# A change to a kernel

A Trainium2 kernel in Tile. Each change is traced through the code before it is run; then its result is given, and at the end why.

## The inputs

From the reference program:

~~~python
D_MODEL = 1024
BATCH = 1
SEQ = 1024
DEPTH = 1
CONV_CH = D_MODEL // 2
CONV_WIDTH = 31
DA_HEADS = 4
DA_HEAD_DIM = 64
DA_V_DIM = 2 * DA_HEAD_DIM
ATTN_W = DA_HEADS * DA_V_DIM
N_BRANCH = 2
COL_CONV = 2 * CONV_CH
COL_Q = DA_HEADS * 2 * DA_HEAD_DIM
COL_K = DA_HEADS * 2 * DA_HEAD_DIM
COL_V = ATTN_W
COL_GATE = N_BRANCH * D_MODEL
IN_COLS = COL_CONV + COL_Q + COL_K + COL_V + COL_GATE
N_GROUPS = 4
EXPERTS_PER_GROUP = 8
N_EXPERTS = N_GROUPS * EXPERTS_PER_GROUP
TOP_K_IN_GROUP = 2
D_EXPERT = D_MODEL // 2
Q_BLOCK = 128
ROW_BLOCK = 128
EPS = 1e-6
kernel_name = "hybrid_conv_diffattn_hmoe_block"
_drawn_inputs = setup_inputs
def setup_inputs(seed: int = 0) -> dict:
    key = jax.random.key(seed)
    ks = jax.random.split(key, 26)
    f32 = jnp.float32
    def nrm(k, shape, scale):
        return jax.random.normal(k, shape, f32) * scale
    L, D, C = DEPTH, D_MODEL, CONV_CH
    return {
        "x": nrm(ks[0], (BATCH, SEQ, D), 1.0),
        "attn_norm_g": 1.0 + nrm(ks[1], (L, D), 0.05),
        "w_in": nrm(ks[2], (L, D, IN_COLS), D ** -0.5),
        "conv_dw_w": nrm(ks[3], (L, CONV_WIDTH, C), CONV_WIDTH ** -0.5),
        "conv_dw_b": nrm(ks[4], (L, C), 0.02),
        "conv_ln_g": 1.0 + nrm(ks[5], (L, C), 0.05),
        "conv_ln_b": nrm(ks[6], (L, C), 0.02),
        "w_conv_out": nrm(ks[7], (L, C, D), C ** -0.5),
        "q_norm_g": 1.0 + nrm(ks[8], (L, DA_HEAD_DIM), 0.05),
        "k_norm_g": 1.0 + nrm(ks[9], (L, DA_HEAD_DIM), 0.05),
        "lambda_q1": nrm(ks[10], (L, DA_HEAD_DIM), 0.1),
        "lambda_k1": nrm(ks[11], (L, DA_HEAD_DIM), 0.1),
        "lambda_q2": nrm(ks[12], (L, DA_HEAD_DIM), 0.1),
        "lambda_k2": nrm(ks[13], (L, DA_HEAD_DIM), 0.1),
        "subln_g": 1.0 + nrm(ks[14], (L, DA_V_DIM), 0.05),
        "w_attn_out": nrm(ks[15], (L, ATTN_W, D), ATTN_W ** -0.5),
        "w_out": nrm(ks[16], (L, D, D), D ** -0.5),
        "ffn_norm_g": 1.0 + nrm(ks[17], (L, D), 0.05),
        "w_router_group": nrm(ks[18], (L, D, N_GROUPS), D ** -0.5),
        "b_router_group": nrm(ks[19], (L, N_GROUPS), 0.01),
        "w_router_expert": nrm(ks[20], (L, D, N_EXPERTS), D ** -0.5),
        "b_router_expert": nrm(ks[21], (L, N_EXPERTS), 0.01),
        "w_gate_e": nrm(ks[22], (L, N_EXPERTS, D, D_EXPERT), D ** -0.5),
        "w_up_e": nrm(ks[23], (L, N_EXPERTS, D, D_EXPERT), D ** -0.5),
        "w_down_e": nrm(ks[24], (L, N_EXPERTS, D_EXPERT, D), D_EXPERT ** -0.5),
    }
def setup_inputs(seed=0):
    import zlib
    import numpy as np
    out = dict(_drawn_inputs(seed))
    spreads = {}
    factors = {'conv_ln_b': 3.378, 'lambda_q1': 4.68, 'b_router_group': 5.086, 'b_router_expert': 4.785}
    for name, (base, spread) in spreads.items():
        noise = np.random.default_rng([zlib.crc32(name.encode()), seed]).standard_normal(out[name].shape)
        drawn = base * np.exp(spread * noise) if base else spread * noise
        out[name] = __import__('jax').numpy.asarray(drawn.astype(out[name].dtype))
    for name, factor in factors.items():
        out[name] = (out[name] * factor).astype(out[name].dtype)
    return out
~~~

## The kernel

This version passes the check below. Parts that the changes do not touch are left out, as marked.

~~~python
import math
from contextlib import nullcontext
import numpy as np
import concourse.bass as bass
import concourse.tile as tile
from concourse import mybir
from concourse.masks import make_identity
F32 = mybir.dt.float32
F32R = mybir.dt.float32r
BF = mybir.dt.bfloat16
I32 = mybir.dt.int32
U32 = mybir.dt.uint32
AF = mybir.ActivationFunctionType
ALU = mybir.AluOpType
PSUM = bass.MemoryType.PSUM
AX = mybir.AxisListType.X
P = 128
D = 1024
T = 1024
NT = T // P
ND = D // P
H = 4
HD = 64
C = 512
NCB = C // P
KW = 31
E = 32
NG = 4
EG = 8
F = 512
NF = F // P
COLS = 4608
ATT = H * P
CQ, CK, CV, CG0, CG1 = 1024, 1536, 2048, 2560, 3584
EPS = 1e-6
LAM_INIT = 0.8 - 0.6 * math.exp(-0.3 * 0)
NEG = -1.0e30
LW = 8 + E
MAGIC = float(0x5F3759DF)
def row_bcast(ap, n):
    return bass.AP(tensor=ap.tensor, offset=ap.offset, ap=[[0, P], [1, n]])
class Block:
    def __init__(self, tc, ins, outs, dbg=None):
        self.tc, self.nc = tc, tc.nc
        self.i = ins
        self.out = outs[0]
        self.dbg = dbg or {}
        self.groups = {2: (0, 2), 4: (2, 2), 6: (4, 2), 7: (6, 1)}
        self.modeB, self.modeC = 99, 31
        self.loads, self.window, self.rawA, self.rawB, self.rawC, self.nsplit, self.ny, self.ngx = [], 5, 11, 1, 0, 4, 2, 2
    def rsqrt(self, pool, out, ss, w, mul, tag):
        nc = self.nc
        v = pool.tile([P, w], F32, name=tag + "v")
        y = pool.tile([P, w], F32, name=tag + "y")
        t = pool.tile([P, w], F32, name=tag + "t")
        nc.vector.tensor_scalar(v, ss, mul, EPS, op0=ALU.mult, op1=ALU.add)
        nc.vector.tensor_scalar(y.bitcast(I32), v.bitcast(I32), 1, None, op0=ALU.logical_shift_right)
        nc.vector.tensor_scalar(y.bitcast(I32), y.bitcast(I32), -1.0, MAGIC, op0=ALU.mult, op1=ALU.add)
        nc.vector.tensor_scalar(v, v, -0.5, None, op0=ALU.mult)
        for k in range(3):
            if w == 1:
                nc.vector.tensor_scalar(t, y, y, v, op0=ALU.mult, op1=ALU.mult)
            else:
                nc.vector.tensor_tensor(t, y, y, op=ALU.mult)
                nc.vector.tensor_tensor(t, t, v, op=ALU.mult)
            nc.vector.scalar_tensor_tensor(out if k == 2 else y, t, 1.5, y, op0=ALU.add, op1=ALU.mult)
    def rsqrt_g(self, pool, out, ss, w, mul, tag):
        nc = self.nc
        v = pool.tile([P, w], F32, name=tag + "v")
        y = pool.tile([P, w], F32, name=tag + "y")
        t = pool.tile([P, w], F32, name=tag + "t")
        nc.vector.tensor_scalar(v, ss, mul, EPS, op0=ALU.mult, op1=ALU.add)
        nc.vector.tensor_scalar(y.bitcast(I32), v.bitcast(I32), 1, None, op0=ALU.logical_shift_right)
        nc.vector.tensor_scalar(y.bitcast(I32), y.bitcast(I32), -1.0, MAGIC, op0=ALU.mult, op1=ALU.add)
        g = nc.gpsimd
        for k in range(3):
            g.tensor_tensor(t, y, y, op=ALU.mult)
            g.tensor_tensor(t, t, v, op=ALU.mult)
            g.tensor_scalar(t, t, -0.5, 1.5, op0=ALU.mult, op1=ALU.add)
            g.tensor_tensor(out if k == 2 else y, t, y, op=ALU.mult)
    def split(self, hi, lo, src, eng=None):
        self.nc.scalar.activation(hi, src, AF.Copy)
        (eng or self.nc.vector).tensor_tensor(lo, src, hi.bitcast(F32), op=ALU.subtract)
    def mm3(self, ps, lh, ll, rh, rl, first, last):
        mm = self.nc.tensor.matmul
        mm(ps, lhsT=lh, rhs=rh, start=first, stop=False)
        mm(ps, lhsT=lh, rhs=rl, start=False, stop=False)
        mm(ps, lhsT=ll, rhs=rh, start=False, stop=last)
    def dump(self, name, src):
        if name in self.dbg:
            self.nc.sync.dma_start(self.dbg[name], src)
    def consts(self):
        nc = self.nc
        cp = self.cp = self.tc.alloc_tile_pool(name="const", bufs=1, side="left")
        self.ident = cp.tile([P, P], F32, name="ident")
        make_identity(nc, self.ident)
        warm = cp.tile([P, 1], F32, name="warm")
        nc.scalar.activation(warm, self.ident[:, 0:1], AF.Exp)
        self.identb = cp.tile([P, P], BF, name="identb")
        self.cmask = cp.tile([P, P], BF, name="cmask")
        self.vec = cp.tile([P, 32], F32, name="vec")
        self.dw = cp.tile([P, KW, NCB], F32, name="dw")
        self.nlam = cp.tile([P, 1], F32, name="nlam")
# ... lines 104 to 126 left out
    def consts_late(self, pp):
# ... lines 128 to 131 left out
        pv = pp.tile([P, 2, P], F32, name="pt", tag="T", bufs=2)
# ... lines 133 to 149 left out
    def v(self, name, k=0):
        r, n = self.col[name]
        return self.vec[:, r + k:r + k + 1]
    def prep_init(self):
        nc, i, tc = self.nc, self.i, self.tc
        self.hp = tc.alloc_tile_pool(name="hT", bufs=1, side="left", reuse_waits="tile")
        self.hTh = self.hp.tile([P, ND, T], F32R, name="hTh")
        self.hTl = self.hp.tile([P, ND, T], F32R, name="hTl")
        self.xo = tc.alloc_tile_pool(name="xo", bufs=2, side="left", reuse_waits="tile")
        self.xts = self.big("xts", [P, 4, D])
        self.xmisc = self.big("xmisc", [P, 4, D])
        self.gb = self.xmisc[:, 0]
    def big(self, name, shape, dt=F32):
        return self.xo.tile(shape, dt, name=name, tag="big", bufs=2)
    def xload(self, tb):
        xf = self.i["x"].rearrange("o t d -> (o t) d")
        self.nc.sync.dma_start(self.xts[:, tb % 4], xf[tb * P:(tb + 1) * P])
    def prep_a(self, *tbs):
        nc, xp = self.nc, self.xp
        n = len(tbs)
        ss = xp.tile([P, 2], F32, name="ss", bufs=3)[:, :n]
        rr = xp.tile([P, 2], F32, name="rr", bufs=3)[:, :n]
        for u, tb in enumerate(tbs):
            nc.scalar.activation(self.xmisc[:, 1], self.xts[:, tb % 4], AF.Square, accum_out=ss[:, u:u + 1])
        self.rsqrt(xp, rr, ss, n, 1.0 / D, f"xn{n}")
        for u, tb in enumerate(tbs):
            self.xr[tb] = rr[:, u:u + 1]
    def prep_g(self, tb):
        xt = self.xts[:, tb % 4]
        self.xg[tb] = xg = xt if tb else self.xmisc[:, 3]
        self.nc.gpsimd.tensor_tensor(xg, xt, self.gb, op=ALU.mult)
    def prep_s(self, tb):
        c = (tb % 2) * P
        self.dg[tb] = dg = self.xmisc[:, 3, c:c + P] if tb else self.xmisc[:, 2, 7 * P:]
        self.nc.vector.tensor_scalar(dg, self.ident, self.xr[tb], None, op0=ALU.mult)
    def prep_b(self, tb, kk):
        with self.tc.high_priority(1):
            self.prep_b_(tb, kk)
    def prep_b_(self, tb, kk):
        nc = self.nc
        sl = slice(tb * P, (tb + 1) * P)
        pt = self.ps.tile([P, 4, P], F32, name="pt", tag="T", bufs=2)
        for k in range(4):
            nc.tensor.matmul(pt[:, k], lhsT=self.xg[tb][:, (kk + k) * P:(kk + k + 1) * P], rhs=self.dg[tb],
                             start=True, stop=True)
        self.split(self.hTh[:, kk:kk + 4, sl], self.hTl[:, kk:kk + 4, sl], pt)
    def load_split(self, srcs, shape, tag, pool=None, eng=None):
        nc = self.nc
        pool = pool or self.wp
        raw = pool.tile(shape, F32, name="wr" + tag, bufs=3 if tag == "b" else self.rawb)
        for dst, src in srcs(raw):
            (eng or nc.sync).dma_start(dst, src)
        hi = pool.tile(shape, F32R, name="wh" + tag)
        lo = pool.tile(shape, F32R, name="wl" + tag)
        self.split(hi, lo, raw)
        return hi, lo
    def attention(self):
# ... lines 207 to 210 left out
        def wload(h, c):
            k0 = 2 * c
            raw = self.wp.tile([P, 2, 3, P], F32, name="wra", bufs=self.rawb)
            for k in range(2):
                src = bass.AP(tensor=win.tensor, offset=win.offset + (k0 + k) * P * COLS + CQ + h * P,
                              ap=[[COLS, P], [ATT, 3], [1, P]])
                nc.sync.dma_start(raw[:, k], src)
            st[h]["raw"].append(raw)
        def wsplit(h, c, eng=None):
            raw = st[h]["raw"][c]
            hi = self.wp.tile([P, 2, 3, P], F32R, name="wha")
            lo = self.wp.tile([P, 2, 3, P], F32R, name="wla")
            self.split(hi, lo, raw, eng)
            st[h]["W"].append((hi, lo))
        def proj_mm(h, tb, k):
            s = st[h]
            sl = slice(tb * P, (tb + 1) * P)
            if k == 0:
                s["pq"] = self.ps.tile([P, 512], F32, name="pq", tag="mm", bufs=2)
            wh, wl = s["W"][k // 2]
            self.mm3(s["pq"][:, :3 * P], self.hTh[:, k, sl], self.hTl[:, k, sl],
                     wh[:, k % 2].rearrange("p a b -> p (a b)"),
                     wl[:, k % 2].rearrange("p a b -> p (a b)"), k == 0, k == ND - 1)
        def proj_out(h, tb):
            s = st[h]
            pq = s["pq"]
            rq = ap.tile([P, 4, HD], F32, name="rq", bufs=3)
            nc.scalar.activation(rq.rearrange("p a b -> p (a b)"), pq[:, :2 * P], AF.Copy)
            sq = ap.tile([P, 4, HD], F32, name="sqq", bufs=1)
            nc.scalar.activation(sq.rearrange("p a b -> p (a b)"), pq[:, :2 * P], AF.Square)
            vv = ap.tile([P, P], F32, name="vv", bufs=13)
            nc.scalar.activation(vv, pq[:, 2 * P:3 * P], AF.Copy)
            s["sq"] = sq
            s["R"].append(rq)
            s["V"].append(vv)
        def proj_ss(h, tb):
            s = st[h]
            nc.vector.tensor_reduce(s["ss"][:, tb], s["sq"], axis=AX, op=ALU.add)
        def qk_chain(h, p):
            s = st[h]
            sl = slice(2 * p, 2 * p + 2)
            self.rsqrt_g(ap, s["rr"][:, sl].rearrange("p a b -> p (a b)"), s["ss"][:, sl].rearrange("p a b -> p (a b)"),
                         8, 1.0 / HD, "qk")
        def qkt_a(h, tb):
            s = st[h]
            dd = ap.tile([P, 4, 2, HD], F32, name="dd", bufs=2)
            nc.vector.tensor_tensor(dd, s["R"][tb].unsqueeze(2).to_broadcast([P, 4, 2, HD]),
                                    s["rr"][:, tb].unsqueeze(2).unsqueeze(3).to_broadcast([P, 4, 2, HD]), op=ALU.mult)
            s["dd"].append(dd)
        def qkt_b(h, tb, u):
# ... lines 261 to 263 left out
            if tb % 2 == 0:
                s["K"].append(ap.tile([P, 2, 2, 2 * P], F32R, name="kk", bufs=5))
                s["Q"].append(ap.tile([P, 2, 2 * P], F32R, name="qq", bufs=3))
            kk, qq = s["K"][-1], s["Q"][-1]
            pt = self.ps.tile([P, 4, P], F32, name="pt", tag="T", bufs=2)
# ... lines 269 to 278 left out
        def score(h, qb, c):
            s = st[h]
            n = (qb + 1) * P
            if c == 0:
                s["sm"][qb] = ap.tile([P, 4], F32, name="sm", bufs=3)
                s["ee"][qb] = []
            sc = self.ps.tile([P, T], F32, name="sc", tag="sc", bufs=2)
# ... lines 286 to 292 left out
            mx = ap.tile([P, 1], F32, name="mx", bufs=4)
            nc.vector.tensor_reduce(mx, sc[:, :n], axis=AX, op=ALU.max, negate=True)
            ee = ap.tile([P, T], F32, name="ee", bufs=4)
            nc.scalar.activation(ee[:, :n], sc[:, :n], AF.Exp, bias=mx, accum_out=s["sm"][qb][:, c:c + 1])
            s["ee"][qb].append(ee)
        def combine(h, qb):
            s = st[h]
            n = (qb + 1) * P
            sm, (e0, e1) = s["sm"][qb], s["ee"][qb]
            nc.vector.reciprocal(sm[:, 2:4], sm[:, 0:2])
            nc.vector.tensor_scalar(sm[:, 3:4], sm[:, 3:4], self.nlam, sm[:, 0:1], op0=ALU.mult, op1=ALU.mult)
            nc.vector.scalar_tensor_tensor(e0[:, :n], e1[:, :n], sm[:, 3:4], e0[:, :n], op0=ALU.mult, op1=ALU.add)
        def av_t(h, qb):
            s = st[h]
            s["at"] = []
            if qb == 0:
                s["so"] = ap.tile([P, NT], F32, name="so", bufs=2)
                s["ov"] = ap.tile([P, NT, P], F32, name="ov", tag="ov", bufs=2)
            for j0 in range(0, qb + 1, 4):
                m = min(4, qb + 1 - j0)
                pt = self.ps.tile([P, 4, P], F32, name="pt", tag="T", bufs=2)
                for j in range(m):
                    nc.tensor.transpose(pt[:, j], s["ee"][qb][0][:, (j0 + j) * P:(j0 + j + 1) * P], self.ident)
                at = ap.tile([P, 4, P], F32, name="at", tag="at", bufs=2)
                nc.scalar.activation(at[:, :m], pt[:, :m], AF.Copy)
                s["at"].append(at)
        def av(h, qb):
            s = st[h]
            sm = s["sm"][qb]
            po = self.ps.tile([P, 512], F32, name="po", tag="mm", bufs=2)[:, :P]
            for j in range(qb + 1):
                nc.tensor.matmul(po, lhsT=s["at"][j // 4][:, j % 4], rhs=s["V"][j], start=j == 0, stop=j == qb)
            nc.scalar.activation(s["ov"][:, qb], po, AF.Copy, scale=sm[:, 2:3])
            osq = ap.tile([P, P], F32, name="osq", bufs=1)
            nc.scalar.activation(osq, s["ov"][:, qb], AF.Square, accum_out=s["so"][:, qb:qb + 1])
        def finish_chain(h):
            s = st[h]
            s["ro"] = ap.tile([P, NT], F32, name="ro", bufs=1)
            self.rsqrt_g(ap, s["ro"], s["so"], NT, 1.0 / P, "on")
        def finish_scale(h):
            s = st[h]
            for u in range(NT):
                ov = s["ov"][:, u]
                nc.scalar.activation(ov, ov, AF.Copy, scale=s["ro"][:, u:u + 1])
        def finish(h, q0):
            s = st[h]
            gs = self.v("subln_g")
            pt = self.ps.tile([P, 4, P], F32, name="pt", tag="T", bufs=2)
            for u in range(4):
                nc.tensor.transpose(pt[:, u], s["ov"][:, q0 + u], self.ident)
            sl = slice(q0 * P, (q0 + 4) * P)
            src = pt.rearrange("p a b -> p (a b)")
            nc.scalar.activation(self.oTh[:, h, sl], src, AF.Copy, scale=gs)
            st["pin"] = nc.vector.scalar_tensor_tensor(self.oTl[:, h, sl], src, gs, self.oTh[:, h, sl].bitcast(F32),
                                                       op0=ALU.mult, op1=ALU.subtract).ins
        NU = H * NT
        for h in range(H):
            st[h] = dict(W=[], K=[], Q=[], V=[], R=[], raw=[], sm={}, ee={})
        def at(u):
            return divmod(u, NT) if 0 <= u < NU else None
        def start_head(h):
            st[h]["ss"] = ap.tile([P, NT, 4], F32, name="qss", bufs=2)
            st[h]["rr"] = ap.tile([P, NT, 4], F32, name="qrr", bufs=2)
        E_ = mybir.EngineType
        with tc.manual_schedule(engines={E_.PE, E_.Activation}):
# ... lines 358 to 382 left out
            for U in range(NU + 7):
# ... lines 384 to 387 left out
                if U == NU:
                    self.wp.release()
                    self.wp = tc.alloc_tile_pool(name="wB", bufs=5, side="left", reuse_waits="tile")
                    self.yp = tc.alloc_tile_pool(name="yy", bufs=4, side="left", reuse_waits="tile")
# ... lines 392 to 434 left out
                def scale_qk():
                    if qk:
                        st[qk[0]]["dd"] = []
                        with tc.issue_after(st["pin"]) if "pin" in st else nullcontext():
                            qkt_a(qk[0], qk[1])
                            qkt_a(qk[0], qk[1] + 1)
                        st.pop("pin", None)
# ... lines 442 to 444 left out
                for c in plan:
# ... lines 446 to 468 left out
                    elif c == "Q":
                        if done:
                            finish(fin2[0], 0)
                        if qk:
                            qkt_b(*qk, 1)
                    elif c == "k" and U == 1:
                        self.consts_late(self.ps)
                if last:
                    finish_scale(fin[0])
                if pj:
                    if h + 1 < H and tb == NT - 2:
                        wsplit(h + 1, 0)
                    if turn:
# ... lines 482 to 485 left out
        self.ps.release()
        return conv
    def conv_late(self):
        nc = self.nc
        for sg, y in self.late:
            nc.scalar.activation(sg, sg, AF.Sigmoid)
            nc.vector.tensor_tensor(y, y, sg, op=ALU.mult)
    def conv_proj(self):
        nc, i = self.nc, self.i
        win = i["w_in"].rearrange("o (k p) n -> p (o k) n", p=P)
        def part(cb, q):
            def srcs(raw):
                return [(raw[:, :, s], win[:, 2 * q:2 * q + 2, c + cb * P:c + (cb + 1) * P])
                        for s, c in enumerate((0, C))]
            return self.load_split(srcs, [P, 2, 2, P], "b")
        nxt = [part(0, q) for q in range(ND // 2)]
        yield
        for cb in range(NCB):
            W, nxt = nxt, []
            yy = self.yp.tile([P, KW - 1 + T], F32, name="yy", bufs=2)
            nc.vector.memset(yy[:, :KW - 1], 0.0)
            for th in range(2):
                sl = slice(th * 512, (th + 1) * 512)
                for s in (1, 0):
                    pc = self.ps.tile([P, 512], F32, name="pc", tag="mm")
                    for k in range(ND):
                        if (th, s) == (1, 0) and k % 2 == 0 and cb + 1 < NCB:
                            nxt.append(part(cb + 1, k // 2))
                        wh, wl = W[k // 2]
                        self.mm3(pc, wh[:, k % 2, s], wl[:, k % 2, s], self.hTh[:, k, sl], self.hTl[:, k, sl],
                                 k == 0, k == ND - 1)
                        if k < ND - 1:
                            yield
                    if s == 1:
                        tail = self.tail
                        sg = self.yp.tile([P, 512], F32, name="csg", bufs=2)
                        nc.scalar.activation(sg, pc, AF.Copy if tail else AF.Sigmoid)
                    else:
                        y = yy[:, KW - 1 + th * 512:KW - 1 + (th + 1) * 512]
                        if tail:
                            nc.scalar.activation(y, pc, AF.Copy)
                            self.late.append((sg, y))
                        else:
                            nc.vector.tensor_tensor(y, pc, sg, op=ALU.mult)
                    yield
            self.taps += self.tap_list(cb, yy)
    def tap_list(self, cb, yy):
        nc = self.nc
        w = lambda j: self.dw[:, j, cb:cb + 1]
        def tap(j):
            if j == 0:
                self.acs[cb] = self.cv.tile([P, T], F32, name="ac", bufs=NCB)
                nc.vector.tensor_scalar(self.acs[cb], yy[:, 0:T], w(0), self.v("conv_dw_b", cb), op0=ALU.mult,
                                        op1=ALU.add)
            else:
                ac = self.acs[cb]
                nc.vector.scalar_tensor_tensor(ac, yy[:, j:j + T], w(j), ac, op0=ALU.mult, op1=ALU.add)
        return [lambda j=j: tap(j) for j in range(KW)]
    def fill(self, n):
        for f in self.taps[:n]:
            f()
        del self.taps[:n]
    def norm_stats(self, th):
        nc, cv = self.nc, self.cv
        mv = cv.tile([P, 4, 2], F32, name="mv", bufs=2)
        z = [self.yp.tile([P, KW - 1 + T], F32, name="yy", bufs=2) for _ in range(2)]
        self.zs = zs = [z[t // 2][:, t % 2 * 512:(t % 2 + 1) * 512] for t in range(4)]
        for t, zt in enumerate(zs):
            pt = self.psT.tile([P, 4, P], F32, name="pt", tag="T", bufs=2)
            for cb in range(NCB):
                c0 = th * 512 + t * P
                nc.tensor.transpose(pt[:, cb], self.acs[cb][:, c0:c0 + P], self.ident)
            nc.scalar.activation(zt, pt.rearrange("p a b -> p (a b)"), AF.Copy)
            st = cv.tile([P, 6], F32, name="st", bufs=2)
            nc.vector.bn_stats(st, zt)
            nc.vector.bn_aggr(mv[:, t], st)
        rr = cv.tile([P, 4], F32, name="crr", bufs=2)
        self.rsqrt(cv, rr, mv[:, :, 1], 4, 1.0, "cn")
        for t in range(4):
            nc.vector.tensor_scalar(zs[t], zs[t], mv[:, t, 0:1], rr[:, t:t + 1], op0=ALU.subtract, op1=ALU.mult)
    def norm_silu(self, th):
        nc = self.nc
        sl = slice(th * 512, (th + 1) * 512)
        for cb in range(NCB):
            g, b = self.v("conv_ln_g", cb), self.v("conv_ln_b", cb)
            pt = self.psT.tile([P, 4, P], F32, name="pt", tag="T", bufs=2)
            for t in range(4):
                nc.tensor.transpose(pt[:, t], self.zs[t][:, cb * P:(cb + 1) * P], self.ident)
            src = pt.rearrange("p a b -> p (a b)")
            sg = self.yp.tile([P, 512], F32, name="csg", bufs=2)
            nc.scalar.activation(sg, src, AF.Sigmoid, scale=g, bias=b)
            zz = self.acs[cb][:, sl]
            nc.scalar.activation(zz, src, AF.Identity, scale=g, bias=b)
            nc.vector.tensor_tensor(zz, zz, sg, op=ALU.mult)
    def norm_split(self, th):
        sl = slice(th * 512, (th + 1) * 512)
        for cb in range(NCB):
            self.split(self.hTh[:, cb, sl], self.hTh[:, NCB + cb, sl], self.acs[cb][:, sl])
    def gate_load(self, c):
        win = self.i["w_in"].rearrange("o (k p) n -> p (o k) n", p=P)
        return [self.load_split(lambda raw: [(raw, win[:, k:k + 4, c:c + P])], [P, 4, P], "b") for k in (0, 4)]
    def gate(self, Wg, th, sg):
        sl = slice(th * 512, (th + 1) * 512)
        pg = self.ps.tile([P, 512], F32, name="pg", tag="mm")
        for k in range(ND):
            self.mm3(pg, Wg[k // 4][0][:, k % 4], Wg[k // 4][1][:, k % 4], self.hTh[:, k, sl], self.hTl[:, k, sl],
                     k == 0, k == ND - 1)
        self.nc.scalar.activation(sg, pg, AF.Sigmoid)
    def branch(self, Wo, bh, bl, th):
        sl = slice(th * 512, (th + 1) * 512)
        pb = self.psT2.tile([P, 512], F32, name="pb", tag="pb", bufs=2)
        for k in range(4):
            self.mm3(pb, Wo[0][:, k], Wo[1][:, k], bh[:, k, sl], bl[:, k, sl], k == 0, k == 3)
        return pb
    def merge_attn(self, fills):
        nc = self.nc
        wo = self.i["w_attn_out"].rearrange("o (k p) n -> p (o k) n", p=P)
        def branch(j, Wo, sgs):
            for th in range(2):
                pb = self.branch(Wo, self.oTh, self.oTl, th)
                nc.vector.tensor_tensor(self.mg[th][:, j], pb, sgs[th], op=ALU.mult)
        pend = None
        for j in range(ND):
            Wg = self.gate_load(CG1 + j * P)
            Wo = self.load_split(lambda raw: [(raw, wo[:, :, j * P:(j + 1) * P])], [P, 4, P], "o", self.wo)
            sgs = [self.wo.tile([P, 512], F32, name="msg", bufs=2) for _ in range(2)]
            for th in range(2):
                self.gate(Wg, th, sgs[th])
            if pend:
                branch(*pend)
            pend = j, Wo, sgs
            self.fill(fills)
        branch(*pend)
    def merge_conv(self, fills, steps):
        nc = self.nc
        wo = self.i["w_conv_out"].rearrange("o (k p) n -> p (o k) n", p=P)
        s2 = [self.big(f"s2{th}", [P, ND, T // 2]) for th in range(2)]
        Wg = {}
        for j in range(ND - 2):
            Wg = self.gate_load(CG0 + j * P)
            for th in range(2):
                self.gate(Wg, th, s2[th][:, j])
            self.fill(fills)
            for f, th in steps.get(j, ()):
                f(th)
        Wg = [self.gate_load(CG0 + j * P) for j in (ND - 2, ND - 1)]
        for th in range(2):
            for q in range(2):
                self.gate(Wg[q], th, s2[th][:, ND - 2 + q])
            if th == 0:
                for f, t in steps.get(ND - 1, ()):
                    f(t)
                self.norm_split(0)
        def wload(j):
            raw = self.wo.tile([P, 4, P], F32, name="wro")
            nc.sync.dma_start(raw, wo[:, :, j * P:(j + 1) * P])
            if j < 2:
                hi = self.wo.tile([P, 4, P], F32R, name="who")
                lo = self.wo.tile([P, 4, P], F32R, name="wlo")
            else:
                hi, lo = (self.hTl[:, j, h * 512:(h + 1) * 512].rearrange("p (a b) -> p a b", b=P) for h in range(2))
            self.split(hi, lo, raw)
            return hi, lo
        Wo = [wload(0), wload(1)]
        for th in range(2):
            for j in range(ND):
                if th == 0 and j + 2 < ND:
                    Wo.append(wload(j + 2))
                if (th, j) == (0, 2):
                    self.norm_split(1)
                pb = self.branch(Wo[j], self.hTh[:, :NCB], self.hTh[:, NCB:], th)
                sg, mg = s2[th][:, j], self.mg[th][:, j]
                nc.vector.tensor_tensor(sg, pb, sg, op=ALU.mult)
                nc.vector.tensor_tensor(mg, mg, sg, op=ALU.add)
    def out_load(self, n):
        wo = self.i["w_out"].rearrange("o (k p) n -> p (o k) n", p=P)
        W = []
        for k0 in range(0, ND, 2):
            raw = self.we.tile([P, 2, 512], F32, name="wor", bufs=2)
# ... lines 665 to 667 left out
            for k in range(2):
                if k0 + k < 6:
                    pool, nb = (self.we, 10) if k0 + k < 5 else (self.ep, 2)
                    hi = pool.tile([P, 512], F32R, name="wow", bufs=nb)
                    lo = pool.tile([P, 512], F32R, name="wow", bufs=nb)
                else:
                    hi = self.wo.tile([P, 512], F32R, name="who")
                    lo = self.wo.tile([P, 512], F32R, name="wlo")
# ... lines 676 to 678 left out
    def mg_split(self, tb):
        pool = self.ea if tb % 2 else self.we
        mh = pool.tile([P, ND, P], F32R, name="mh")
        ml = pool.tile([P, ND, P], F32R, name="ml")
        self.split(mh, ml, self.mg[tb // 4][:, :, tb % 4 * P:(tb % 4 + 1) * P])
        return mh, ml
    def out_proj(self):
# ... lines 686 to 689 left out
        W = self.out_load(0)
        for n in range(2):
# ... lines 692 to 694 left out
            gb2 = ep.tile([P, 512], F32, name="gb2", bufs=1)
            nc.scalar.dma_start(gb2, row_bcast(i["ffn_norm_g"][:, ns], 512))
            m = self.m0 if n == 0 else m
            for tb in range(NT):
                sl = slice(tb * P, (tb + 1) * P)
                xt = self.wo.tile([P, 512], F32, name="wro", bufs=2)
# ... lines 701 to 704 left out
                px = self.ps.tile([P, 512], F32, name="px", tag="mm", bufs=3)
# ... lines 706 to 714 left out
                if n == 0 and tb == NT - 1:
                    m = self.mg_split(0)
                    W = self.out_load(1)
                nc.vector.tensor_tensor(xt, xt, px, op=ALU.add)
                nc.scalar.dma_start(self.out[sl, ns], xt)
                sq = self.wo.tile([P, 512], F32, name="msg", bufs=2)
                nc.scalar.activation(sq, xt, AF.Square, accum_out=self.ss[:, tb, n:n + 1])
                uu = ep.tile([P, 512], F32, name="uu", bufs=2)
# ... lines 723 to 728 left out
    def scaled(self, uu, xt, gb2):
        by = lambda a: a.rearrange("t (p k) -> t k p", k=4)
        self.nc.gpsimd.tensor_tensor(uu.rearrange("t (k p) -> t k p", k=4), by(xt), by(gb2), op=ALU.mult)
    def out_last(self, px, mh, ml, W, xt, prev, gb2):
# ... lines 733 to 735 left out
        for h in range(2):
# ... lines 737 to 747 left out
            pt = self.ps.tile([P, 4, P], F32, name="pt", tag="T", bufs=2)[:, :2]
            for k in range(2):
                nc.tensor.transpose(pt[:, k], xt[:, h * w + k * P:h * w + (k + 1) * P], self.ident)
            if h == 0:
                hT = self.ep.tile([P, 4, P], F32, name="h2T", bufs=1)
            nc.scalar.activation(hT[:, 2 * h:2 * h + 2], pt, AF.Copy)
            sq = self.wo.tile([P, 512], F32, name="msg", bufs=2)[:, :w]
# ... lines 755 to 761 left out
        uu = self.ep.tile([P, 512], F32, name="uu", bufs=2)
        self.scaled(uu, xt, gb2)
        nc.scalar.dma_start(self.h2d[sl, ns], uu)
    def logits_part(self, tb, hT, h):
        nc = self.nc
        pl = self.pl[:, tb]
        if h == 0:
            nc.tensor.matmul(pl, lhsT=self.ident, rhs=self.pla[:, tb], start=True, stop=False)
        for k in range(2 * h, 2 * h + 2):
            nc.tensor.matmul(pl, lhsT=hT[:, k], rhs=self.wr[:, 4 + k], start=False, stop=k == 3)
    def logits_t(self, tb, n, x):
        nc = self.nc
        pt = self.ps.tile([P, 4, P], F32, name="pt", tag="T", bufs=2)
        for k in range(4):
            nc.tensor.transpose(pt[:, k], x[:, k * P:(k + 1) * P], self.ident)
        hT = self.ep.tile([P, 4, P], F32, name="h2T", bufs=1)
        nc.scalar.activation(hT, pt, AF.Copy)
        self.hT = hT
    def logits(self, tb, n, x):
        nc, hT = self.nc, self.hT
        if tb == 0:
            self.pl = self.ps.tile([P, NT, LW], F32, name="pl", tag="r", bufs=1)
        pl = self.pl[:, tb]
        for k in range(4):
            nc.tensor.matmul(pl, lhsT=hT[:, k], rhs=self.wr[:, 4 * n + k], start=k == 0, stop=n == 0 and k == 3)
        if n == 1:
            nc.tensor.matmul(pl, lhsT=self.ident, rhs=self.pla[:, tb], start=False, stop=True)
        elif tb == NT - 1:
            nc.scalar.activation(self.pla, self.pl, AF.Copy)
    def route_init(self):
# ... lines 792 to 794 left out
        self.wr = ep.tile([P, ND, G0 + E], F32, name="wrt")
# ... lines 796 to 800 left out
        self.br = ep.tile([P, G0 + E], F32, name="brt")
# ... lines 802 to 805 left out
        self.io128 = cp.tile([P, P], F32, name="io128")
        nc.gpsimd.iota(self.io128, pattern=[[1, P]], base=0, channel_multiplier=0, **it)
        self.io32 = self.io128[:, :E]
        self.grp = cp.tile([P, NG, EG], F32, name="grp")
        nc.gpsimd.iota(self.grp, pattern=[[1, NG], [0, EG]], base=0, channel_multiplier=0, **it)
        self.idm = cp.tile([P, NT], F32, name="idm")
        nc.gpsimd.iota(self.idm, pattern=[[P, NT]], base=-T, channel_multiplier=1, **it)
        lt = ep.tile([P, 2, 2, P], F32, name="S")[:, 0, 0]
# ... lines 814 to 816 left out
        self.ltri = ep.tile([P, P], BF, name="ltri")
        nc.vector.tensor_copy(self.ltri, lt)
        self.ones = ep.tile([P, P], BF, name="ones")
        nc.vector.memset(self.ones, 1.0)
        self.cnt = cp.tile([P, E], F32, name="cnt")
        self.tbl = cp.tile([P, 3, E], F32, name="tbl")
        self.oh = cp.tile([P, NT, 2, E], F32, name="oh")
        self.slot = cp.tile([P, NT, 2], F32, name="slot")
        self.wt = cp.tile([P, NT, 2], F32, name="wt")
        self.rr = cp.tile([P, NT], F32, name="rr")
        self.ss = ep.tile([P, NT, 2], F32, name="fss")
        self.ssl = ep.tile([P, 1], F32, name="fsl")
        self.pla = ep.tile([P, NT, LW], F32, name="pla")
        self.ohb = ep.tile([P, NT, E], BF, name="ohb")
        self.ptb = self.ps.tile([P, 512], F32, name="ptb", tag="tb", bufs=1)
    def route(self, t0, G):
        nc, ep = self.nc, self.ep
        V = nc.vector
        ts = slice(t0, t0 + G)
        small = lambda w, name, dt=F32: ep.tile([P, 2] + w, dt, name=name, bufs=1)[:, :G]
# ... lines 837 to 867 left out
        pr = self.ps.tile([P, 4, E], F32, name="pr", tag="r2", bufs=1)
# ... lines 869 to 889 left out
        slot = self.slot[:, ts]
        V.tensor_reduce(slot, ev, axis=AX, op=ALU.add)
        S = small([2, P], "S")
        V.tensor_tensor(S, row(self.io128.unsqueeze(1).unsqueeze(1), G, 2, P), bc2(slot, P), op=ALU.is_equal)
# ... lines 894 to 898 left out
        if last:
            self.idx = self.rp.tile([P, E], I32, name="idx")
            self.slots(self.idx, self.ptb[:, :E])
            V.tensor_copy(self.tbl.rearrange("p a b -> p (a b)"), self.ptb[:, :3 * E])
            pc = self.ps.tile([P, 4, E], F32, name="pr", tag="r2", bufs=1)
# ... lines 904 to 906 left out
    def slots(self, idx, ids):
        self.nc.vector.tensor_scalar(idx, ids, float(T), None, op0=ALU.add)
    def gather(self, idx, gx):
        self.nc.gpsimd.indirect_dma_start(out=gx, out_offset=None, in_=self.h2d,
                                          in_offset=bass.IndirectOffsetOnAxis(ap=idx, axis=0),
                                          bounds_check=T - 1, oob_is_err=False)
    def x_front(self, gx):
        nc, mp = self.nc, self.xp
        xh = self.xq.tile([P, ND, P], F32R, name="xh", bufs=2)
        xl = mp.tile([P, ND, P], F32R, name="xl", bufs=2)
        for k0 in range(0, ND, 4):
            pt = self.ps.tile([P, 4, P], F32, name="pt", tag="T", bufs=2)
            for k in range(4):
                nc.tensor.transpose(pt[:, k], gx[:, (k0 + k) * P:(k0 + k + 1) * P], self.ident)
            self.split(xh[:, k0:k0 + 4], xl[:, k0:k0 + 4], pt)
        return xh, xl
    def proj_f(self, xh, xl, w):
        pg = self.ps.tile([P, F], F32, name="pg", tag="mm", bufs=4)
        for k in range(ND):
            wh, wl = w[k]
            self.mm3(pg, xh[:, k], xl[:, k], wh, wl, k == 0, k == ND - 1)
        return pg
    def hidden(self, sg, pg, pu, r, n=1):
        self.nc.scalar.activation(sg, pg, AF.Silu, scale=r)
        w = F // n
        for q in range(n):
            sl = slice(q * w, (q + 1) * w)
            ins = self.nc.vector.scalar_tensor_tensor(sg[:, sl], pu[:, sl], r, sg[:, sl], op0=ALU.mult, op1=ALU.mult)
        return ins.ins
    def hid_t(self, sg, n=1):
        nc, mp = self.nc, self.xp
        dh = mp.tile([P, NF, P], F32R, name="dh")
        dl = mp.tile([P, NF, P], F32R, name="dl")
        w = NF // n
        for q in range(n):
            pt = self.ps.tile([P, 4, P], F32, name="pt", tag="T", bufs=2)[:, :w]
            for k in range(w):
                c = q * w + k
                nc.tensor.transpose(pt[:, k], sg[:, c * P:(c + 1) * P], self.ident)
            self.split(dh[:, q * w:(q + 1) * w], dl[:, q * w:(q + 1) * w], pt)
        return dh, dl
    def expert_down(self, dh, dl, wd, wcol, idx):
        nc, mp = self.nc, self.xp
        py = self.ps.tile([P, D], F32, name="py", tag="py", bufs=1)
# ... lines 951 to 955 left out
        y = mp.tile([P, D], F32, name="y", bufs=self.ny)
        nc.scalar.activation(y, py, AF.Copy, scale=wcol)
# ... lines 958 to 960 left out
    def chunk_dma(self, src):
# ... lines 962 to 964 left out
        raw = pool.tile([P, 2048], F32, name="ra")
# ... lines 966 to 970 left out
        if len(self.loads) > ring + self.window:
            self.tc.add_manual_dep(d.ins, self.loads[-1 - self.window].name,
# ... lines 973 to 975 left out
    def chunk_split(self, raw):
        hi = self.xp.tile(list(raw.shape), F32R, name="ch", bufs=self.nsplit)
        lo = self.xp.tile(list(raw.shape), F32R, name="cl", bufs=self.nsplit)
        self.split(hi, lo, raw)
        return [(hi[:, q], lo[:, q]) for q in range(raw.shape[1])]
    def load_raw(self, e):
        i = self.i
        wg = i["w_gate_e"][0, e].rearrange("(c p k) f -> c p (k f)", p=P, k=4)
        wu = i["w_up_e"][0, e].rearrange("(c p k) f -> c p (k f)", p=P, k=4)
        wd = i["w_down_e"][0, e].rearrange("(k p) f -> p k f", p=P)
        return ([self.chunk_dma(wg[c]) for c in range(2)],
                [self.chunk_dma(wu[c]) for c in range(2)],
                [self.chunk_dma(wd[:, k:k + 2]) for k in (0, 2)])
    def experts(self):
# ... lines 990 to 993 left out
        gx = [self.xq.tile([P, D], F32, name=f"gx{k}") for k in range(self.ngx)]
# ... lines 995 to 997 left out
        S = [dict() for _ in range(E)]
# ... lines 999 to 1003 left out
        def down(p):
            dd = self.hid_t(p["sg"])
            yield
            wd = sum([self.chunk_split(r) for r in p["raw"][2]], [])
            self.expert_down(*dd, wd, self.tbl[:, 1, p["e"]:p["e"] + 1], col(p["e"]))
            yield
        for e, cur in enumerate(S):
# ... lines 1011 to 1026 left out
            cur["sg"] = mp.tile([P, F], F32, name="sg")
# ... lines 1028 to 1034 left out
        for _ in down(S[E - 1]):
            pass
    def overflow_init(self):
        nc, cp = self.nc, self.rp
        V = nc.vector
        nb = self.nb = cp.tile([P, E], F32, name="nb")
        V.tensor_scalar(nb, self.cnt, float(P), None, op0=ALU.is_gt)
        for m in range(2, T // P):
            V.scalar_tensor_tensor(nb, self.cnt, float(P * m), nb, op0=ALU.is_gt, op1=ALU.add)
        a, b = cp.tile([P, E], F32, name="cuma"), cp.tile([P, E], F32, name="cumb")
# ... lines 1045 to 1052 left out
        self.novf = cp.tile([P, 1], I32, name="novf")
        V.tensor_copy(self.novf, a[:, E - 1:])
    def overflow(self):
        nc, tc, i = self.nc, self.tc, self.i
        V = nc.vector
        mp = self.xp
        it = mp.tile([P, 1], F32, name="it")
        V.memset(it, 0.0)
        one = mp.tile([P, E], F32, name="one")
        V.memset(one, 1.0)
        gx = mp.tile([P, D], F32, name="ogx")
# ... lines 1064 to 1069 left out
        with tc.For_i(0, n, 1):
            t = lambda shape, name, dt=F32: mp.tile(shape, dt, name=name)
# ... lines 1072 to 1081 left out
            for src, st in ((wg, 4), (wu, 4), (wd, 2)):
                for k in range(0, 2 * st, st):
                    raw = mp.tile([P, 2048], F32, name="oraw", bufs=6)
# ... lines 1085 to 1102 left out
            pb = self.ps.tile([P, F], F32, name="pb", tag="mm", bufs=4)
            for tb in range(NT):
                for k in range(2):
                    S = mp.tile([P, P], F32, name="oS", bufs=2)
# ... lines 1107 to 1118 left out
            sg = mp.tile([P, F], F32, name="sg")
            self.hidden(sg, pg, pu, tb2[:, 2:3])
            dd = self.hid_t(sg)
            self.expert_down(*dd, split(4), tb2[:, 1:2], idx)
_INS = ["x", "attn_norm_g", "w_in", "conv_dw_w", "conv_dw_b", "conv_ln_g", "conv_ln_b", "w_conv_out",
# ... lines 1124 to 1126 left out
def block_kernel(tc, ins, outs, dbg=None):
    b = Block(tc, ins, outs, dbg)
    nc = tc.nc
    b.consts()
    b.rawb = 3
    b.xp = tc.alloc_tile_pool(name="attn", bufs=2, side="right", reuse_waits="tile")
    b.ps = tc.alloc_tile_pool(name="psA", bufs=2, space=PSUM, reuse_waits="tile")
    b.prep_init()
    b.wp = tc.alloc_tile_pool(name="wA", bufs=5, side="left", reuse_waits="tile")
    b.taps, b.acs = [], {}
    conv = b.attention()
    b.psT = tc.alloc_tile_pool(name="psT", bufs=1, space=PSUM, reuse_waits="tile")
    b.psT2 = tc.alloc_tile_pool(name="psT2", bufs=1, space=PSUM, reuse_waits="tile")
    b.ps = tc.alloc_tile_pool(name="psB", bufs=4, space=PSUM, reuse_waits="tile")
    b.mp = tc.alloc_tile_pool(name="mg", bufs=1, side="right", reuse_waits="tile")
    b.wo = tc.alloc_tile_pool(name="wO", bufs=2, side="right", reuse_waits="tile")
    b.cv = tc.alloc_tile_pool(name="cv", bufs=1, side="right", reuse_waits="tile")
    for n, _ in enumerate(conv):
        if n % 16 == 15:
            b.fill(7)
    b.mg = [b.mp.tile([P, ND, T // 2], F32, name=f"mg{n}") for n in range(2)]
    with tc.manual_schedule(engines={mybir.EngineType.PE}):
        b.merge_attn(9)
        b.merge_conv(13, {4: [(b.norm_stats, 0)], 5: [(b.norm_silu, 0), (b.norm_stats, 1)],
                            ND - 1: [(b.norm_silu, 1)]})
    b.yp.release()
    b.cv.release()
    b.we = tc.alloc_tile_pool(name="wE", bufs=1, side="right", reuse_waits="tile")
# ... lines 1155 to 1160 left out
    b.rp = tc.alloc_tile_pool(name="route", bufs=1, side="left", reuse_waits="tile")
    b.mrA = tc.alloc_tile_pool(name="mrA", bufs=b.rawA, side="left", reuse_waits="tile")
    b.ep = tc.alloc_tile_pool(name="eproj", bufs=1, side="right", reuse_waits="tile")
    b.ea = tc.alloc_tile_pool(name="eodd", bufs=1, side="right", reuse_waits="tile")
    b.ps = tc.alloc_tile_pool(name="psE", bufs=1, space=PSUM, reuse_waits="tile")
    dp = tc.alloc_tile_pool(name="dram", bufs=1, space=bass.MemoryType.DRAM)
    b.h2d = dp.tile([T, D], F32, name="h2d")
# ... lines 1168 to 1175 left out
    b.xq = tc.alloc_tile_pool(name="moeB", bufs=1, side="right", reuse_waits="tile")
    b.mrB = tc.alloc_tile_pool(name="mrB", bufs=b.rawB, side="right", reuse_waits="tile")
    b.xp = tc.alloc_tile_pool(name="moe", bufs=1, side="right", reuse_waits="tile")
    b.ps = tc.alloc_tile_pool(name="psM", bufs=1, space=PSUM, reuse_waits="tile")
# ... lines 1180 to 1184 left out
    b.xp = b.xq = tc.alloc_tile_pool(name="ovf", bufs=1, side="right", reuse_waits="tile")
# ... lines 1186 to 1191 left out
_OUT_ROWS = T
def kernel(**inputs):
# ... lines 1194 to 1196 left out
    arrays, ins = {}, {}
    for name in _INS:
        a = np.ascontiguousarray(inputs[name])
        arrays[f"in_{name}_dram"] = a
        ins[name] = nc.dram_tensor(f"in_{name}_dram", a.shape, mybir.dt.from_np(a.dtype), kind="ExternalInput").ap()
    out = nc.dram_tensor("out_0_dram", (_OUT_ROWS, D), F32, kind="ExternalOutput").ap()
# ... lines 1203 to 1207 left out
~~~

## The check

Each version is built for the chip and then run in the instruction-level simulator with its race detector on. The run must end, and the outputs must be finite and agree with the reference within bounds. A version can fail by a data race, a semaphore race, a deadlock, NaN or inf, wrong values, a read of memory that it has not written, or a refusal by the build. The simulator fills memory that was never written with NaN and refuses most reads of bytes that still belong to an earlier tile. Tile gives a tile its slot at its first write; tiles of one tag take their slots in the order in which the code first writes them, while other ready work may be reordered; a deadlock over slots is found when the kernel is built.

## Change 1, to the kernel above

~~~diff
--- before.py
+++ after.py
@@ -80,7 +80,7 @@
             g.tensor_tensor(out if k == 2 else y, t, y, op=ALU.mult)
     def split(self, hi, lo, src, eng=None):
         self.nc.scalar.activation(hi, src, AF.Copy)
-        (eng or self.nc.vector).tensor_tensor(lo, src, hi.bitcast(F32), op=ALU.subtract)
+        self.last_split = (eng or self.nc.vector).tensor_tensor(lo, src, hi.bitcast(F32), op=ALU.subtract).ins
     def mm3(self, ps, lh, ll, rh, rl, first, last):
         mm = self.nc.tensor.matmul
         mm(ps, lhsT=lh, rhs=rh, start=first, stop=False)
@@ -489,7 +489,7 @@
         nc = self.nc
         for sg, y in self.late:
             nc.scalar.activation(sg, sg, AF.Sigmoid)
-            nc.vector.tensor_tensor(y, y, sg, op=ALU.mult)
+            self.pin = nc.vector.tensor_tensor(y, y, sg, op=ALU.mult).ins
     def conv_proj(self):
         nc, i = self.nc, self.i
         win = i["w_in"].rearrange("o (k p) n -> p (o k) n", p=P)
@@ -501,15 +501,13 @@
         nxt = [part(0, q) for q in range(ND // 2)]
         yield
         for cb in range(NCB):
-            W, nxt = nxt, []
-            yy = self.yp.tile([P, KW - 1 + T], F32, name="yy", bufs=2)
-            nc.vector.memset(yy[:, :KW - 1], 0.0)
+            W, nxt = nxt or [part(cb, q) for q in range(ND // 2)], []
             for th in range(2):
                 sl = slice(th * 512, (th + 1) * 512)
                 for s in (1, 0):
                     pc = self.ps.tile([P, 512], F32, name="pc", tag="mm")
                     for k in range(ND):
-                        if (th, s) == (1, 0) and k % 2 == 0 and cb + 1 < NCB:
+                        if (th, s) == (1, 0) and k % 2 == 0 and cb == 0:
                             nxt.append(part(cb + 1, k // 2))
                         wh, wl = W[k // 2]
                         self.mm3(pc, wh[:, k % 2, s], wl[:, k % 2, s], self.hTh[:, k, sl], self.hTl[:, k, sl],
@@ -521,12 +519,15 @@
                         sg = self.yp.tile([P, 512], F32, name="csg", bufs=2)
                         nc.scalar.activation(sg, pc, AF.Copy if tail else AF.Sigmoid)
                     else:
+                        if th == 0:
+                            yy = self.yp.tile([P, KW - 1 + T], F32, name="yy", bufs=2)
+                            nc.vector.memset(yy[:, :KW - 1], 0.0)
                         y = yy[:, KW - 1 + th * 512:KW - 1 + (th + 1) * 512]
                         if tail:
                             nc.scalar.activation(y, pc, AF.Copy)
                             self.late.append((sg, y))
                         else:
-                            nc.vector.tensor_tensor(y, pc, sg, op=ALU.mult)
+                            self.pin = nc.vector.tensor_tensor(y, pc, sg, op=ALU.mult).ins
                     yield
             self.taps += self.tap_list(cb, yy)
     def tap_list(self, cb, yy):
@@ -542,8 +543,9 @@
                 nc.vector.scalar_tensor_tensor(ac, yy[:, j:j + T], w(j), ac, op0=ALU.mult, op1=ALU.add)
         return [lambda j=j: tap(j) for j in range(KW)]
     def fill(self, n):
-        for f in self.taps[:n]:
-            f()
+        with self.tc.issue_after(self.pin):
+            for f in self.taps[:n]:
+                f()
         del self.taps[:n]
     def norm_stats(self, th):
         nc, cv = self.nc, self.cv
@@ -597,15 +599,22 @@
         for k in range(4):
             self.mm3(pb, Wo[0][:, k], Wo[1][:, k], bh[:, k, sl], bl[:, k, sl], k == 0, k == 3)
         return pb
-    def merge_attn(self, fills):
+    def conv_block(self, conv, halves):
+        for n in halves:
+            for _ in range(16):
+                next(conv, None)
+            self.fill(n)
+    def merge_attn(self, conv, blocks, fills):
         nc = self.nc
         wo = self.i["w_attn_out"].rearrange("o (k p) n -> p (o k) n", p=P)
         def branch(j, Wo, sgs):
             for th in range(2):
                 pb = self.branch(Wo, self.oTh, self.oTl, th)
-                nc.vector.tensor_tensor(self.mg[th][:, j], pb, sgs[th], op=ALU.mult)
+                self.pin = nc.vector.tensor_tensor(self.mg[th][:, j], pb, sgs[th], op=ALU.mult).ins
         pend = None
         for j in range(ND):
+            if j in blocks:
+                self.conv_block(conv, blocks[j])
             Wg = self.gate_load(CG1 + j * P)
             Wo = self.load_split(lambda raw: [(raw, wo[:, :, j * P:(j + 1) * P])], [P, 4, P], "o", self.wo)
             sgs = [self.wo.tile([P, 512], F32, name="msg", bufs=2) for _ in range(2)]
@@ -616,7 +625,9 @@
             pend = j, Wo, sgs
             self.fill(fills)
         branch(*pend)
-    def merge_conv(self, fills, steps):
+        for _ in conv:
+            pass
+    def merge_conv(self, fills, stop, steps):
         nc = self.nc
         wo = self.i["w_conv_out"].rearrange("o (k p) n -> p (o k) n", p=P)
         s2 = [self.big(f"s2{th}", [P, ND, T // 2]) for th in range(2)]
@@ -625,7 +636,8 @@
             Wg = self.gate_load(CG0 + j * P)
             for th in range(2):
                 self.gate(Wg, th, s2[th][:, j])
-            self.fill(fills)
+            self.pin = self.last_split
+            self.fill(fills if j + 1 < stop else 99)
             for f, th in steps.get(j, ()):
                 f(th)
         Wg = [self.gate_load(CG0 + j * P) for j in (ND - 2, ND - 1)]
@@ -1141,13 +1153,13 @@
     b.mp = tc.alloc_tile_pool(name="mg", bufs=1, side="right", reuse_waits="tile")
     b.wo = tc.alloc_tile_pool(name="wO", bufs=2, side="right", reuse_waits="tile")
     b.cv = tc.alloc_tile_pool(name="cv", bufs=1, side="right", reuse_waits="tile")
-    for n, _ in enumerate(conv):
-        if n % 16 == 15:
-            b.fill(7)
     b.mg = [b.mp.tile([P, ND, T // 2], F32, name=f"mg{n}") for n in range(2)]
     with tc.manual_schedule(engines={mybir.EngineType.PE}):
-        b.merge_attn(9)
-        b.merge_conv(13, {4: [(b.norm_stats, 0)], 5: [(b.norm_silu, 0), (b.norm_stats, 1)],
+        for _ in range(8):
+            next(conv)
+        b.fill(8)
+        b.merge_attn(conv, {2: (5, 6), 4: (5, 6)}, 8)
+        b.merge_conv(6, 4, {4: [(b.norm_stats, 0)], 5: [(b.norm_silu, 0), (b.norm_stats, 1)],
                             ND - 1: [(b.norm_silu, 1)]})
     b.yp.release()
     b.cv.release()
~~~

### Trace

1. The diff, in order.
 - `split` keeps the DVE subtract instruction in `self.last_split`.
 - `conv_late` keeps its DVE multiply in `self.pin`.
 - `conv_proj`: `W` is loaded lazily when `nxt` is empty, and the prefetch runs only for `cb == 0` (tags `whb`/`wlb`). The `yy` tile (tag `yy`, `bufs=2`) and its memset move to the point before the first y write. That multiply becomes `self.pin`.
 - `fill` wraps the taps in `issue_after(self.pin)`.
 - New `conv_block`: 16 `next` calls, then a fill, once per half.
 - `merge_attn`: conv blocks at j=2 and j=4, the branch multiply becomes the pin, and the generator is drained at the end.
 - `merge_conv`: the pin is the last split, and a flush of 99 comes once `j + 1 < stop` is false.
 - `block_kernel`: the old drain loop goes. Eight `next` calls, `b.fill(8)` and the new arguments come in, all inside the PE-manual region.

2. `last_split` and the type of the pin. `gate_load` calls `split` with `eng=None`, so in `merge_conv` the pin is a DVE instruction, and the taps are DVE too. The edge therefore applies. Those gate splits do not depend on taps: they read `raw` and write `hi`/`lo`. This place is sound.

3. Yield count. The generator yields once after the first parts. Each cb then yields 2 × 2 × 8 = 32 times: seven times among the k steps and once after the s block. `self.taps += self.tap_list(cb, yy)` stands after the last yield of a cb, so it runs only on the following `next`.

4. How far does `attention` advance `conv`? The deciding lines are left out. Two printed facts bound it. First, a tap with j=0 uses `self.cv.tile(...)`, and `b.cv` is allocated only after `conv = b.attention()` returns, so no tap was emitted inside attention. Second, `yy` has two slots, so at most cb0 and cb1 can be written before any tap runs. The numbers 8 + 32 + 32 fit a generator that stands 8 yields short of the end of cb1, leaving cb2 and cb3 for the two blocks. The prefetch only at `cb == 0` fits the same reading.

5. Weight slots under that reading. Pool `wB` has 5 buffers, and `whb` holds 4 parts per cb. After the eight `next` calls cb1's matmuls are all issued and nothing is prefetched, so the two parts of `gate_load` find room. At j=2 the four parts of cb2 follow the gate parts of j=1, whose matmuls come earlier in PE order. Nothing blocks here. Were the stop in the middle of a cb, four held parts plus two gate parts would exceed 5, and the gate for th=0 needs `Wg[1]` while `Wg[0]` is still wanted for th=1. That would stall as well, so no such alignment helps.

6. `csg` (`bufs=2`): each one of `conv_proj` is consumed by the s==0 multiply that follows, or by `conv_late` for tail entries. It closes in that order, except that the call of `conv_late` is unseen.

7. Taps emitted, by hand. `b.fill(8)`: cb0 taps 0..7. j=0 ends with `self.fill(fills)`, fills=8: taps 8..15. j=1: taps 16..23. At the start of j=2, 24 of cb0's 31 taps have been emitted, and 24..30 remain at the head of `self.taps`.

8. The block at j=2, `blocks[2] = (5, 6)`. The first `next` resumes after cb1's last yield, appends cb1's 31 taps and starts cb2. Calls 1 to 8 are (th, s) = (0, 1). Calls 9 to 16 are (0, 0). Call 16 executes `yy = self.yp.tile(..., name="yy", bufs=2)`, the memset, and `self.pin = nc.vector.tensor_tensor(y, pc, sg, op=ALU.mult).ins`. Were `tail` still true, the y write would be on ACT and the pin would stay older, but the memset would still come first. `self.tail` is set in unseen lines; the passing code's post-attention loop and the moved pin suggest it is false here.

9. Does the third `yy` have a slot? The two slots hold cb0's and cb1's tiles. Cb1's has all 31 of its taps to come. Cb0's is read by taps 24..30 through `yy[:, j:j + T]`, so its release depends on them. The memset of cb2's `yy`, its first write, must wait for those seven taps.

10. Where do those seven taps go? `self.fill(5)` right after call 16 emits taps 24..28 under `issue_after(self.pin)`, and the pin is now the multiply into cb2's `yy`. Each of these DVE taps thereby gets an edge to that multiply and may not precede it. The multiply needs the slot, and the slot needs the taps. The cycle is: multiply into cb2's `yy` → slot of cb0's `yy` → cb0 taps 24..28 → that multiply.

11. Can reordering break it? DVE is not in `engines={mybir.EngineType.PE}`, so without the pin the taps could be scheduled ahead of the memset, as in the old `fill`, which had no edge. The added edge forbids exactly that. Freeing the other slot instead fails too, since cb1's taps are emitted later still, under later pins.

12. The block at j=4 for the same shape. Before its first half the count is 24 + 5 + 6 + 8 + 8 = 51 taps. Cb3's `yy` needs cb1's tile, free after 62. The same cycle would recur there.

13. Remaining places. `for _ in conv: pass` appends cb3's taps before `merge_conv`. Emitted by then: 8 + 64 + 22 = 94 requested against 93 available. `merge_conv` then takes 6 three times and 99 at j=3, which completes cb3's 31 before `norm_stats` at j=4. Values would be right if the schedule existed. The `yy` tiles of `norm_stats` come after all the taps.

14. Weighing. The only fault found is the slot cycle on tag `yy` at j=2, independent of timing and met when the schedule is built. What remains uncertain is the unseen stopping point of `attention` and the value of `tail`. The forecast is a deadlock over slots at the build.

Verdict before the run: it deadlocks (chance of passing: 10 in 100).

### Result

The version deadlocked.

~~~text
DeadlockException: Deadlock detected!
Tile yy_4331 (needed by I-4332, InstMemset from kernel.py::524) is waiting for a slot of tag 'yy' (without tag= or offset=, a tile's tag is its name) of pool 'yy' (bufs=2); all of that tag's slots are held by yy_3656, yy_3951.
Tile whb_4770 (needed by I-4772, InstActivation from kernel.py::82) is waiting for a slot of tag 'whb' (without tag= or offset=, a tile's tag is its name) of pool 'wB' (bufs=5); all of that tag's slots are held by whb_4618, whb_4625, whb_4632, whb_4639, whb_4764.
Tile wrb_4979 (needed by I-4980, InstDMACopy from kernel.py::201) is waiting for a slot of tag 'wrb' (without tag= or offset=, a tile's tag is its name) of pool 'wB' (bufs=3); all of that tag's slots are held by wrb_4768, wrb_4871, wrb_4877.
Tile who_4885 (needed by I-4887, InstActivation from kernel.py::82) is waiting for a slot of tag 'who' (without tag= or offset=, a tile's tag is its name) of pool 'wO' (bufs=2); all of that tag's slots are held by who_4521, who_4776.
Tile wro_5099 (needed by I-5100, InstDMACopy from kernel.py::201) is waiting for a slot of tag 'wro' (without tag= or offset=, a tile's tag is its name) of pool 'wO' (bufs=2); all of that tag's slots are held by wro_4883, wro_4991.
Tile csg_4668 (needed by I-4669, InstActivation from kernel.py::520) is waiting for a slot of tag 'csg' (without tag= or offset=, a tile's tag is its name) of pool 'yy' (bufs=2); all of that tag's slots are held by csg_4304, csg_4364.
Tile pc_4703 (needed by I-4704, InstMatmult from kernel.py::86) is waiting for a slot of tag 'mm' of pool 'psB' (bufs=4); all of that tag's slots are held by pc_4306, pc_4366, pc_4643, pc_4670.
If the tiles on a line above must be live at the same time, raise bufs= for their tag or give some of them another tag.
  line 1215, in kernel: with tile.TileContext(nc) as tc:
~~~

## Trying a fix

Steps 9 and 10 found this fault: yy_4331, with its memset I-4332, is cb2's tile, and yy_3656 and yy_3951 are cb0's and cb1's. The remaining lines queue behind it. A repair can emit the older tile's taps before `self.pin` moves; doing so beside `yy` also covers cb3.

~~~diff
--- before.py
+++ after.py
@@ -521,4 +521,6 @@
                     else:
                         if th == 0:
+                            if cb > 1:
+                                self.fill(len(self.taps) - KW)
                             yy = self.yp.tile([P, KW - 1 + T], F32, name="yy", bufs=2)
                             nc.vector.memset(yy[:, :KW - 1], 0.0)
~~~

At cb2 the list holds 7 + 31 taps, so seven are emitted under the older pin; at cb3 four of cb1's are. Each `yy` then has a free slot without waiting on its own multiply. The last 31 stay for later fills, and cb3's are flushed before `norm_stats`. The risk is a slot wait on `whb` or `csg` that the first fault hid, or an unseen effect of left-out lines; the printed order shows none. Chance of passing: 84 in 100.

The patched version passed the check.

The pass confirms the slot cycle and shows that no fault of another kind was hidden behind it. The patch cures the fault: taps that free a slot now come before the pin moves. The pins, the later `yy` and the block layout stay; seven taps and then four move earlier. Emitting the older tile's taps early is one repair and not the only one: by step 11, those taps without the edge to the pin could also be ordered ahead of the memset. The counts seven and four rest on a guess at `attention`'s left-out stopping point, though the computed `len(self.taps) - KW` adapts. The patched version was not run on a chip.

## Why change 1 failed

The deciding rule joins Tile's slot rule to the code: a tile takes its slot at its first write, so the taps that free that slot must not be ordered behind an instruction that writes the new tile. Before the change `fill` added no edge, and DVE is outside `manual_schedule`, so the taps could be ordered ahead of the memset that waited for them.

On a chip. The build stops while the instructions are being ordered, so no program exists and nothing reaches a chip.

The trace in hindsight. The forecast was right. Step 10 decided it, on step 7's count of 24 taps and step 9's two slots.

Step 4's stopping point of `attention` rested on left-out lines, as did `tail` in step 8. The result agrees with the first: a third `yy` without a slot and two held. It also shows that `tail` is false at cb2: with `tail` true the pin would have stayed at an older multiply, `fill(5)` and `fill(6)` would have emitted the seven taps under it, and `yy_4331` would have had its slot.

Step 14 calls the cycle at j=2 the only fault found, which is too narrow, since step 12 had found the same cycle at j=4. That second shortage, 51 taps against 62, is not reported on its own line. In the patched version the first flush raises that count to 58, and the flush at cb3 supplies the other four.

Step 13's 94 requests against 93 taps recount correctly for the failing version.

To carry over. When a change pins readers of a rotating tile behind a later instruction, count the readers emitted before each new tile of that tag: if a reader of the tile whose slot it takes is pinned behind an instruction that depends on the new tile's first write, the build finds a cycle. A pin that does not depend on the new tile makes no such cycle.
